# A change to a kernel

A Trainium2 kernel in raw Bass for eight cores. Each change is traced through the code before it is run; then its result is given, and at the end why.

## The inputs

From the reference program:

~~~python
D_MODEL = 1024
BATCH = 16
SEQ = 256
DEPTH = 2
DEC_BATCH = 4
DEC_SEQ = 1024
GRID_W = 64
GROUP_W = D_MODEL // 4
CONV_W = 31
CHUNK = 128
GMLP_HEADS = 4
GMLP_HD = GROUP_W // GMLP_HEADS
POOL_WINDOWS = (2, 4, 8, 16)
POOL_GROUPS = len(POOL_WINDOWS)
POOL_GW = GROUP_W // POOL_GROUPS
RET_HEADS = 4
RET_HD = GROUP_W // RET_HEADS
RET_CHUNK = 128
ROPE_BASE = 10000.0
D_FF = -(-8 * D_MODEL // (3 * 256)) * 256
IN_COLS = 11 * GROUP_W
EPS = 1e-6
F32 = jnp.float32
def setup_inputs(seed: int = 0) -> dict:
    key = jax.random.key(seed)
    ks = jax.random.split(key, 32)
    nrm = lambda k, shape, s: jax.random.normal(k, shape, F32) * s
    gam = 1.0 - 2.0 ** jnp.linspace(-5.0, -12.0, RET_HEADS, dtype=F32)
    logit = jnp.log(gam) - jnp.log1p(-gam)
    return {
        'x_prompt': nrm(ks[0], (BATCH, SEQ, D_MODEL), 1.0),
        'x_sample': nrm(ks[1], (DEC_BATCH, DEC_SEQ, D_MODEL), 1.0),
        'state_ret': nrm(ks[2], (DEC_BATCH, DEPTH, 2, RET_HEADS, RET_HD, RET_HD), 0.25),
        'c': nrm(ks[3], (DEC_BATCH, D_MODEL), 1.0),
        'c_ctx': nrm(ks[4], (D_MODEL,), 1.0),
        'w_ada': nrm(ks[5], (DEPTH, D_MODEL, 6 * D_MODEL), 0.5 * D_MODEL ** -0.5),
        'b_ada': nrm(ks[6], (DEPTH, 6 * D_MODEL), 0.02),
        'g_norm1': 1.0 + nrm(ks[7], (DEPTH, D_MODEL), 0.02),
        'g_norm2': 1.0 + nrm(ks[8], (DEPTH, D_MODEL), 0.02),
        'w_in': nrm(ks[9], (DEPTH, D_MODEL, IN_COLS), D_MODEL ** -0.5),
        'w_out': nrm(ks[10], (DEPTH, D_MODEL, D_MODEL), D_MODEL ** -0.5),
        'conv_dw': nrm(ks[11], (DEPTH, CONV_W, GROUP_W), CONV_W ** -0.5),
        'conv_b': nrm(ks[12], (DEPTH, GROUP_W), 0.02),
        'conv_ln_g': 1.0 + nrm(ks[13], (DEPTH, GROUP_W), 0.02),
        'conv_ln_b': nrm(ks[14], (DEPTH, GROUP_W), 0.02),
        'conv_pw': nrm(ks[15], (DEPTH, GROUP_W, GROUP_W), GROUP_W ** -0.5),
        'gmlp_ws': nrm(ks[16], (DEPTH, GMLP_HEADS, CHUNK, CHUNK), CHUNK ** -0.5),
        'gmlp_b': 1.0 + nrm(ks[17], (DEPTH, GMLP_HEADS, CHUNK), 0.02),
        'pool_w': nrm(ks[18], (DEPTH, POOL_GROUPS, POOL_GW, POOL_GW), POOL_GW ** -0.5),
        'pool_scale': 1.0 + nrm(ks[19], (DEPTH, GROUP_W), 0.02),
        'ret_decay': logit[None, None, :] + nrm(ks[20], (DEPTH, 2, RET_HEADS), 0.05),
        'w_ffn_in': nrm(ks[21], (DEPTH, D_MODEL, 2 * D_FF), D_MODEL ** -0.5),
        'w_ffn_out': nrm(ks[22], (DEPTH, D_FF, D_MODEL), D_FF ** -0.5),
        'g_final': 1.0 + nrm(ks[23], (D_MODEL,), 0.02),
    }
~~~

## The kernel

This version passes the check below. Parts that the changes do not touch are left out, as marked.

~~~python
import contextlib
import math
import numpy as np
import concourse.bass as bass
import concourse.mybir as mybir
from concourse.bass_utils import run_bass_kernel_spmd
F32 = mybir.dt.float32
BF16 = mybir.dt.bfloat16
ALU = mybir.AluOpType
AF = mybir.ActivationFunctionType
DEPTH = 2
DFF = 2816
EPS = 1e-6
FFN_ORDER = ([(j, half) for half in range(2) for j in range(4)] + [(j, half) for j in range(4, 22) for half in range(2)])
FIRST_MODS = (2, 3, 0, 1)
MODS = [(l, cc) for l in range(DEPTH) for cc in FIRST_MODS + tuple(range(4, 12))]
# ... lines 17 to 19 left out
NSLOT = 4
SLOTW = 4096
ACT_WORDS = 12416
ARENA_WORDS = 17792
POOL_W = (2, 4, 8, 16)
class Sig:
    def __init__(self, prog, name, step=1):
        self.sem = prog.stack.enter_context(prog.nc.semaphore(name))
        self.value = prog.counts.setdefault(name, {})
        self.final = prog.final
        self.step = step
        self.n = 0
    def mark(self, *key):
        self.n += self.step
        if self.final:
            assert self.value[key] == self.n, (key, self.n)
        else:
            assert key not in self.value, key
            self.value[key] = self.n
        return self.sem
    def at(self, *key):
        return self.value[key] if self.final else self.value.get(key, 1)
# ... lines 42 to 44 left out
class Arena:
# ... lines 46 to 53 left out
    def alloc(self, dtype, shape):
# ... lines 55 to 66 left out
        elif len(shape) == 4:
            ap = ap.rearrange("p (a b c) -> p a b c", a=shape[1], b=shape[2])
        elif len(shape) == 5:
# ... lines 70 to 111 left out
    return off, cur
SPBF_OFF, NB = _spbf_layout()
class Ring:
    def __init__(self, prog, name, tiles):
        self.tiles = tiles
        self.order = prog.counts.setdefault(name + "_order", {})
        self.final = prog.final
        self.n = 0
        self.full = Sig(prog, name + "_full")
        self.by_act = Sig(prog, name + "_by_act")
        self.by_dve = Sig(prog, name + "_by_dve")
    def take(self, e, *key):
        if not self.final:
            self.order[key] = self.n
            self.order[self.n] = key
        assert self.order[key] == self.n
        before = self.order.get(self.n - len(self.tiles))
        self.n += 1
        if before is not None:
            reader = self.by_dve if before in self.by_dve.value else self.by_act
            e.wait_ge(reader.sem, reader.at(*before))
        return self.of(*key)
    def of(self, *key):
        return self.tiles[self.order.get(key, 0) % len(self.tiles)]
# ... lines 136 to 142 stand in the diff
                 (('ada', l, 8), 3), (('ada', l, 9), 0), (('gu', l), 3), (('wo', l, 0), 0), (('wo', l, 1), 1),
                 (('ffi', l, 0), 2), (('ada', l, 10), 3), (('ffi', l, 1), 3), (('ffi', l, 2), 0), (('ada', l, 11), 1), (('ffi', l, 3), 1)]
        for jj in range(4, 11):
            if l == 0 and jj < 8:
                names.append((('ada', 1, FIRST_MODS[jj - 4]), (jj + 2) % 4))
            names.append((('ffi', l, jj), (jj + 2) % 4))
        names += [(('ffo', l, i // 8, i % 8), (1 + i) % 4) for i in range(16)]
        order += [(name, (slot + l) % 4) for name, slot in names]
    return order
def _chunk_row(name):
    kind, l = name[0], name[1]
    per_layer = {k: n // 2 for k, n, _ in CHUNK_KINDS}[kind]
    return l * per_layer + (name[-1] if len(name) > 2 else 0)
def _chunk_view(name, s):
    kind = name[0]
    if kind in ('rk', 'rq', 'gu'):
        return s.rearrange("p (kt t c) -> p kt t c", kt=8, t=4)
    if kind == 'pool':
        return s[:, 0:2048].rearrange("p (kt c) -> p kt c", kt=8)
    if kind == 'dg':
        return s[:, 0:3968].rearrange("p (k c) -> p k c", k=31)
    if kind == 'ffi':
        return s.rearrange("p (kt two c) -> p kt two c", kt=8, two=2)
    if kind == 'ffo':
        return s[:, 0:2816].rearrange("p (j c) -> p j c", j=22)
    return s.rearrange("p (kt c) -> p kt c", kt=8)
def _emit(counts, final):
    nc = bass.Bass("TRN2", target_bir_lowering=False)
    dram_in = lambda n, s: nc.dram_tensor(n, s, F32, kind="ExternalInput").ap()
# ... lines 172 to 176 left out
    d_w = {kind: dram_in("w_" + kind, [n, 128, words]) for kind, n, words in CHUNK_KINDS}
    words_of = {kind: words for kind, _, words in CHUNK_KINDS}
    d_y = nc.dram_tensor("yT", [1024, 1024], F32, kind="ExternalOutput").ap()
    d_st = nc.dram_tensor("st", [2, 128, 1024], F32, kind="ExternalOutput").ap()
    with contextlib.ExitStack() as st:
        prog = Prog(nc, st, counts, final)
        T = lambda name, shape, dt: st.enter_context(nc.sbuf_tensor(name, shape, dt))
        xT = T("xT_sb", [128, 8, 1024], F32)
        hT = T("hT", [128, 8, 1024], BF16)
        yT = T("yTm", [128, 8, 1024], BF16)
        wring = T("wring", [128, NSLOT, SLOTW], BF16)
        arena_t = T("arena", [128, ARENA_WORDS], F32)
# ... lines 189 to 198 left out
        mod_l = [T("mod%d" % i, [128, 48], F32) for i in range(2)]
# ... lines 200 to 208 left out
        ps = [st.enter_context(nc.psum_tensor("ps%d" % i, [128, 512], F32)) for i in range(8)]
        blk = st.enter_context(nc.Block())
        HS = [slice(0, 512), slice(512, 1024)]
# ... lines 212 to 227 left out
        A = Arena(arena_t, ARENA_WORDS)
# ... lines 229 to 250 left out
        acc = A.alloc(F32, [128, 2, 1024])
        A.reset()
        act = A.alloc(BF16, [128, 22, 1024])
        sgt = A.alloc(F32, [128, 2, 512])
        assert A.off <= ACT_WORDS, A.off
        A.reset()
        s_gmlp = A.alloc(F32, [128, 2, 1024])
        sg = A.alloc(BF16, [128, 2, 1024])
        raw_w = raw.rearrange("p a b c -> p (a b c)")
        sigt = raw_w.bitcast(F32).rearrange("p (a b) -> p a b", a=2)
        am = raw_w.rearrange("p (a b) -> p a b", a=2)
        kept = yT[:, 0:2, :].rearrange("p a b -> p (a b)").bitcast(F32).rearrange("p (a b) -> p a b", a=4)
        dpb = yT[:, 4:6, :]
        qd = [yT[:, t, :] for t in (2, 3, 6, 7)]
        o_sb = ntmp.rearrange("p (t h) c -> p t h c", t=2)
        ob = sqb[:, 0:4, :].rearrange("p (t h) c -> p t h c", t=2)
        rso = rs_n
        big = Ring(prog, "big", ps[0:3])
        duo = Ring(prog, "duo", ps[3:5])
        turn = Ring(prog, "turn", ps[5:7])
        solo = Ring(prog, "solo", ps[7:8])
        sp_in = Sig(prog, "sp_in", 16)
        tab_in = Sig(prog, "tab_in", 16)
        sb_in = Sig(prog, "sb_in", 16)
        rope_in = Sig(prog, "rope_in", 16)
# ... lines 276 to 284 stand in the diff
        dec_act = Sig(prog, "dec_act")
        sq_done = Sig(prog, "sq_done")
        ln_done = Sig(prog, "ln_done")
        rs_done = Sig(prog, "rs_done")
        h_done = Sig(prog, "h_done")
        o_sq = Sig(prog, "o_sq")
        rso_done = Sig(prog, "rso_done")
        s_bf = Sig(prog, "s_bf")
        c_bf = Sig(prog, "c_bf")
# ... lines 294 to 299 stand in the diff
        mask_done = Sig(prog, "mask_done")
        sq_pair = Sig(prog, "sq_pair")
        n_done = Sig(prog, "n_done")
        modA_done = Sig(prog, "modA_done")
        mod_done = Sig(prog, "mod_done")
        hbd_zero = Sig(prog, "hbd_zero")
        qd_done = Sig(prog, "qd_done")
        s_scaled = Sig(prog, "s_scaled")
        s_step = Sig(prog, "s_step")
        o_norm = Sig(prog, "o_norm")
        y_ret = Sig(prog, "y_ret")
        pad_zero = Sig(prog, "pad_zero")
        h_edge = Sig(prog, "h_edge")
        c_norm = Sig(prog, "c_norm")
        pool_d = Sig(prog, "pool_d")
        x_final = Sig(prog, "x_final")
        pool_step = Sig(prog, "pool_step")
# ... lines 317 to 322 stand in the diff
            i = chunk_no[name]
            return slot_in[slot_of[i]].sem, slot_in[slot_of[i]].at(i)
        def state_before(i):
            if i == 0:
                return Sbuf[:, 0, :]
            return Sbuf[:, 1 + i // 2 % 2, :] if i % 2 else kept[:, i // 2 - 1, :]
# ... lines 329 to 336 stand in the diff
            for kt in range(8):
                for g in range(4):
                    ins = e.matmul(prow[g * 32:(g + 1) * 32, 0:128].rearrange("p (q j) -> p q j", q=4), lhsT=silu_c[:, kt, :],
                                   rhs=wv[:, kt, :, g, :], start=(kt == 0), stop=(kt == 7), tile_position=(0, g * 32), skip_group_check=True)
            ins.then_inc(duo.full.mark('mod', l, cc), 1)
        def pe_stats(e, l, w, half):
            pst = solo.take(e, 'stats', l, w, half)
            for kt in range(0, 8, 2):
                e.wait_ge(sq_pair.sem, sq_pair.at(l, w, half, kt))
                ins = e.matmul(pst[:], lhsT=ones_bf[:], rhs=sqb[:, kt, :], start=(kt == 0), stop=(kt == 6))
            ins.then_inc(solo.full.mark('stats', l, w, half), 1)
        def pe_project(e, wv_kt, l, w, half, *key, fine=False):
            pst = big.take(e, *key)
            if not fine:
                e.wait_ge(h_done.sem, h_done.at(l, w, half, 7))
            for kt in range(8):
                if fine:
                    e.wait_ge(h_done.sem, h_done.at(l, w, half, kt))
                ins = e.matmul(pst[:], lhsT=wv_kt(kt), rhs=hT[:, kt, HS[half]], start=(kt == 0), stop=(kt == 7))
            ins.then_inc(big.full.mark(*key), 1)
        def pe_rope(e, l, u):
            s, h, half = UNITS[u]
            e.wait_ge(big.by_dve.sem, big.by_dve.at('qk', l, s, h, half))
            ps2 = duo.take(e, 'rope', l, u)
            e.matmul(ps2[:], lhsT=ident, rhs=raw[:, 0, u % 2, :], start=True, stop=False)
            e.matmul(ps2[:], lhsT=Pm, rhs=raw[:, 1, u % 2, :], start=False, stop=True).then_inc(duo.full.mark('rope', l, u), 1)
        def pe_heads(e, l):
            for u, (s, h, half) in enumerate(UNITS):
                name = ('rk', l) if s == 0 else ('rq', l)
                if half == 0 and h == 0:
                    e.wait_ge(*w_here(name))
                wv = wview(name)
                pe_project(e, lambda kt: wv[:, kt, h, :], l, 0, half, 'qk', l, s, h, half, fine=(s == 0 and h == 0))
# ... lines 370 to 375 left out
                if u in (10, 13):
                    pe_mod(e, l, 4 + (u - 10) // 3)
            pe_rope(e, l, 15)
        def pe_pool_proj(e, l):
            wv = wview(('pool', l))
            e.wait_ge(*w_here(('pool', l)))
            for ti in range(2):
                for half in range(2):
                    pe_project(e, lambda kt: wv[:, kt, ti * 128:(ti + 1) * 128], l, 0, half, 'p', l, ti, half)
        def pe_key_transpose(e, l):
            e.wait_ge(duo.by_act.sem, duo.by_act.at('rope', l, 15))
            for h in range(4):
# ... lines 388 to 390 left out
                for c in range(8):
                    cs = slice(c * 128, (c + 1) * 128)
                    ins = e.transpose(out=pT[:, cs], in_=QK[:, 0, h, cs], identity=ident)
                ins.then_inc(turn.full.mark('tp', l, h), 1)
        def pe_values(e, l):
            wv = wview(('vv', l))
            e.wait_ge(*w_here(('vv', l)))
            for c in range(8):
                pst = big.take(e, 'vv', l, c)
                for kt in range(8):
                    ins = e.matmul(pst[:], lhsT=hT[:, kt, c * 128:(c + 1) * 128], rhs=wv[:, kt, :], start=(kt == 0), stop=(kt == 7))
# ... lines 402 to 415 left out
        def pe_conv_proj(e, l):
            cv = wview(('conv', l))
            e.wait_ge(*w_here(('conv', l)))
# ... lines 419 to 427 left out
        def pe_scores(e, l, c):
            cs = slice(c * 128, (c + 1) * 128)
            ps2 = [duo.take(e, 'att', l, c, d) for d in range(2)]
            for h in range(4):
                for d in range(2):
                    r = slice(d * 64, (d + 1) * 64)
                    ins = e.matmul(ps2[d][:, h * 128:(h + 1) * 128], lhsT=QK[r, 0, h, cs], rhs=QK[r, 1, h, cs], start=True, stop=True,
                                   tile_position=(d * 64, 0))
                    if h == 3:
                        ins.then_inc(duo.full.mark('att', l, c, d), 1)
        def pe_taps(e, l, c, part):
            ti, half = (c // 2) % 2, c // 4
            if c % 2 == 0 and part == 0:
                if c < 4:
                    e.wait_ge(*w_here(('dg', l, ti)))
# ... lines 443 to 445 left out
            dg = wview(('dg', l, ti))
            k0 = (c % 2) * 16 + part * 8
# ... lines 448 to 452 left out
        def pe_read_out(e, l, c):
            cs = slice(c * 128, (c + 1) * 128)
            oc = slice((c % 4) * 128, (c % 4 + 1) * 128)
# ... lines 456 to 458 left out
            e.wait_ge(duo.by_dve.sem, duo.by_dve.at('att', l, c, 1))
            for ti in range(2):
# ... lines 461 to 463 left out
                for part in range(3):
                    for hl in range(2):
                        h = 2 * ti + hl
                        v_h = vv[:, c, 256 + h * 64:256 + (h + 1) * 64]
                        lhsT, rhs = ((Sb[:, c, h, :], qd[h][:, cs]), (v_h, am[:, c % 2, h * 128:(h + 1) * 128]),
                                     (v_h, am[:, c % 2, 512 + h * 128:512 + (h + 1) * 128]))[part]
                        ins = e.matmul(psO[hl * 64:(hl + 1) * 64, oc], lhsT=lhsT, rhs=rhs, start=(part == 0), stop=(part == 2),
# ... lines 471 to 497 left out
        def pe_attention(e, l):
            pe_scores(e, l, 0)
            for c in range(8):
                pe_taps(e, l, c, 0)
                if c == 0:
                    pe_mod(e, l, 6)
                elif c == 4:
                    pe_c_mean(e, l, 0)
                elif c == 5:
                    pe_o_mean(e, l, 1, 0)
                elif c == 6:
# ... lines 509 to 512 left out
                if c == 2:
                    pe_mod(e, l, 7)
                elif c == 3:
                    pe_mod(e, l, 8)
                elif c == 4:
                    pe_o_mean(e, l, 0, 0)
                elif c == 5:
                    pe_c_var(e, l, 0)
                elif c == 6:
                    pe_o_var(e, l, 1, 0)
                    pe_mod(e, l, 9)
                pe_read_out(e, l, c)
        def pe_gate(e, l, ti, half):
            pst = duo.take(e, 'gate', l, ti, half)
# ... lines 527 to 531 left out
            ins.then_inc(duo.full.mark('gate', l, ti, half), 1)
# ... lines 533 to 537 left out
        def pe_gated(e, l):
            gu = wview(('gu', l))
            e.wait_ge(*w_here(('gu', l)))
# ... lines 541 to 565 left out
        def pe_out_proj(e, l):
            wv = [wview(('wo', l, hh)) for hh in range(2)]
            for half in range(2):
# ... lines 569 to 572 left out
                for ct in range(8):
                    if half == 0 and ct % 4 == 0:
                        e.wait_ge(*w_here(('wo', l, ct // 4)))
                    pst = big.take(e, 'wo', l, half, ct)
                    for kt in range(8):
                        ins = e.matmul(pst[:], lhsT=wv[ct // 4][:, kt, (ct % 4) * 128:(ct % 4 + 1) * 128], rhs=yT[:, kt, HS[half]],
# ... lines 579 to 582 left out
                    elif half == 0 and ct in (5, 6):
                        pe_pw(e, l, 1, ct - 5)
                    elif half == 1 and ct == 2:
                        pe_stats(e, l, 1, 0)
                    elif half == 1 and ct == 5:
                        pe_mod(e, l, 10)
        def pe_ffn(e, l):
            for n, (j, half) in enumerate(FFN_ORDER):
                wv = wview(('ffi', l, j // 2))
                cols = slice(j % 2 * 128, (j % 2 + 1) * 128)
                if j % 2 == 0 and half == 0:
                    e.wait_ge(*w_here(('ffi', l, j // 2)))
                pe_project(e, lambda kt: wv[:, kt, 0, cols], l, 1, half, 'G', l, j, half, fine=(j == 0))
                if n == 0:
                    pe_stats(e, l, 1, 1)
                pe_project(e, lambda kt: wv[:, kt, 1, cols], l, 1, half, 'Up', l, j, half, fine=(j == 0))
                if n == 6:
                    pe_mod(e, l, 11)
                elif l == 0 and n in (11, 15, 19, 23):
                    pe_mod(e, 1, FIRST_MODS[n // 4 - 2])
            for half in range(2):
                e.wait_ge(big.by_dve.sem, big.by_dve.at('Up', l, 21, half))
                for ct in range(8):
                    wv = wview(('ffo', l, half, ct))
                    e.wait_ge(*w_here(('ffo', l, half, ct)))
                    pst = big.take(e, 'ffo', l, half, ct)
                    for j in range(22):
                        ins = e.matmul(pst[:], lhsT=wv[:, j, :], rhs=act[:, j, HS[half]], start=(j == 0), stop=(j == 21))
                    ins.then_inc(big.full.mark('ffo', l, half, ct), 1)
                    if half == 1 and ct == 0:
                        pe_stats(e, l + 1, 0, 0)
        @blk.tensor
        def tensor(e):
            e.wait_ge(const_set.sem, const_set.at())
            pe_mod(e, 0, FIRST_MODS[0])
            pe_stats(e, 0, 0, 0)
            for cc in FIRST_MODS[1:]:
                pe_mod(e, 0, cc)
            for l in range(DEPTH):
                pe_heads(e, l)
                pe_pool_proj(e, l)
                pe_key_transpose(e, l)
                pe_values(e, l)
                pe_conv_proj(e, l)
                pe_attention(e, l)
                pe_gated(e, l)
                pe_out_proj(e, l)
                pe_ffn(e, l)
            pe_stats(e, 2, 0, 1)
        def x_ready(e, l, w, half, kt):
            if l == 0 and w == 0:
                e.wait_ge(x_in[half][kt].sem, x_in[half][kt].at())
            elif w == 1:
                e.wait_ge(big.by_dve.sem, big.by_dve.at('wo', l, half, kt))
            else:
                e.wait_ge(big.by_dve.sem, big.by_dve.at('ffo', l - 1, half, kt))
        def act_sq(e, l, w, half, kt):
            x_ready(e, l, w, half, kt)
            if half:
                e.wait_ge(solo.full.sem, solo.full.at('stats', l, w, 0))
            e.activation(out=sqb[:, kt, :], in_=xT[:, kt, HS[half]], func=AF.Square).then_inc(sq_done.mark(l, w, half, kt), 1)
        def act_rs(e, l, w, half):
            e.wait_ge(solo.full.sem, solo.full.at('stats', l, w, half))
            e.activation(out=rs_n[:, half, :], in_=solo.of('stats', l, w, half)[:], func=AF.Ln, bias=EPS, scale=1.0).then_inc(
# ... lines 647 to 649 left out
        def act_shift(e, l, w, half, kt):
# ... lines 651 to 653 left out
            e.activation(out=hT[:, kt, HS[half]], in_=ntmp[:, kt % 4, :], func=AF.Identity,
# ... lines 655 to 669 left out
        def act_heads(e, l):
            for u, (s, h, half) in enumerate(UNITS):
# ... lines 672 to 676 left out
                e.wait_ge(duo.full.sem, duo.full.at('rope', l, u))
                e.activation(out=QK[:, s, h, HS[half]], in_=duo.of('rope', l, u)[:], func=AF.Copy).then_inc(
                    duo.by_act.mark('rope', l, u), 1)
# ... lines 680 to 682 left out
        def act_pool_values(e, l):
            if l == 0:
                e.wait_ge(pad_zero.sem, pad_zero.at('p'))
            for ti in range(2):
                for half in range(2):
                    e.wait_ge(big.full.sem, big.full.at('p', l, ti, half))
                    e.activation(out=pp[:, ti, 2 * half:2 * half + 2, 8:264],
                                 in_=big.of('p', l, ti, half)[:].rearrange("p (s x) -> p s x", s=2), func=AF.Copy).then_inc(
                        big.by_act.mark('p', l, ti, half), 1)
            for c in range(8):
                e.wait_ge(big.full.sem, big.full.at('vv', l, c))
                e.activation(out=vv[:, c, :], in_=big.of('vv', l, c)[:], func=AF.Copy).then_inc(big.by_act.mark('vv', l, c), 1)
        def act_state(e, l, i):
# ... lines 696 to 701 left out
            for d in range(2):
                r = slice(d * 64, (d + 1) * 64)
                c = 7 - i if d else i
                e.activation(out=Sb[r, c, :, :], in_=src[r, :].rearrange("p (h x) -> p h x", h=4), func=AF.Copy,
# ... lines 706 to 723 left out
        def act_c_bf(e, l, half):
# ... lines 725 to 727 left out
            e.activation(out=lnb[:], in_=acc[:, :, HS[half]], func=AF.Copy).then_inc(c_bf.mark(l, half), 1)
# ... lines 729 to 733 left out
        def act_o_out(e, l, ti, half):
            e.wait_ge(turn.full.sem, turn.full.at('o', l, ti, half))
            e.activation(out=o_sb[:, ti, half, :], in_=turn.of('o', l, ti, half)[:], func=AF.Copy)
            e.activation(out=ob[:, ti, half, :], in_=turn.of('o', l, ti, half)[:], func=AF.Copy).then_inc(
# ... lines 738 to 765 left out
        def act_pw(e, l, half, to):
            e.wait_ge(solo.full.sem, solo.full.at('pw', l, half, to))
            e.wait_ge(st_out.sem, st_out.at(l))
            e.activation(out=yT[:, to, HS[half]], in_=solo.of('pw', l, half, to)[:], func=AF.Copy).then_inc(
                solo.by_act.mark('pw', l, half, to), 1)
        def act_pm(e, l, ti, half):
            e.wait_ge(turn.full.sem, turn.full.at('pm', l, ti, half))
            e.activation(out=yT[:, 4 + ti, HS[half]], in_=turn.of('pm', l, ti, half)[:], func=AF.Identity,
# ... lines 774 to 807 left out
        def act_norm2_front(e, l):
            for kt in range(8):
                act_sq(e, l, 1, 0, kt)
            act_rs(e, l, 1, 0)
            for kt in range(8):
                act_shift(e, l, 1, 0, kt)
                act_sq(e, l, 1, 1, kt)
        def act_ffn(e, l):
            for n, (j, half) in enumerate(FFN_ORDER):
                if n == 0:
                    act_rs(e, l, 1, 1)
                e.wait_ge(big.full.sem, big.full.at('G', l, j, half))
                if n >= 2:
                    e.wait_ge(big.by_dve.sem, big.by_dve.at('Up', l, *FFN_ORDER[n - 2]))
                e.activation(out=sgt[:, n % 2, :], in_=big.of('G', l, j, half)[:], func=AF.Silu).then_inc(
                    big.by_act.mark('G', l, j, half), 1)
                if n < 4:
                    act_shift(e, l, 1, 1, 2 * n)
                    act_shift(e, l, 1, 1, 2 * n + 1)
            if l == 0:
                act_decay(e, 1)
            for kt in range(8):
                act_sq(e, l + 1, 0, 0, kt)
            act_rs(e, l + 1, 0, 0)
            for kt in range(8):
# ... lines 833 to 840 stand in the diff
            e.activation(out=lgcol[:], in_=SP('rdcol'), func=AF.Exp, scale=-1.0)
            e.activation(out=lgb[:], in_=SP('rdb'), func=AF.Exp, scale=-1.0).then_inc(lg_exp.mark(), 1)
            e.wait_ge(lg_exp.sem, lg_exp.at())
            e.activation(out=lgcol[:], in_=lgcol[:], func=AF.Ln, bias=1.0)
            e.activation(out=lgb[:], in_=lgb[:], func=AF.Ln, bias=1.0).then_inc(lg_ln.mark(), 1)
# ... lines 846 to 852 stand in the diff
                act_heads(e, l)
                act_pool_values(e, l)
                act_conv_gate(e, l)
                act_attention(e, l)
                act_norm2_front(e, l)
                act_ffn(e, l)
            act_rs(e, 2, 0, 1)
        def dve_mod_fin(e, l, cc):
            e.wait_ge(duo.full.sem, duo.full.at('mod', l, cc))
            i = MODS.index((l, cc))
            if i >= 2:
                e.wait_ge(mod_done.sem, mod_done.at(*MODS[i - 2]))
            e.transpose(out=mod_t[:, i % 2, :], in_=duo.of('mod', l, cc)[:, 0:128]).then_inc(duo.by_dve.mark('mod', l, cc), 1)
            e.wait_ge(duo.by_dve.sem, duo.by_dve.at('mod', l, cc))
            e.tensor_tensor(out=mod_l[l][:, cc * 4:cc * 4 + 4], in0=mod_t[:, i % 2, :].rearrange("p (q j) -> p q j", q=4)[:, :, 0],
                            in1=spc('b_fm', 48 * l + cc * 4, 4), op=ALU.add).then_inc(mod_done.mark(l, cc), 1)
            if cc in (3, 9):
                w = cc // 9
                e.wait_ge(mod_done.sem, mod_done.at(l, cc))
                e.scalar_tensor_tensor(out=modA_l[l][:, 8 * w:8 * w + 8], in0=mod_l[l][:, 8 + 24 * w:16 + 24 * w], scalar=1.0,
                                       in1=spc('g2' if w else 'g1', 8 * l, 8), op0=ALU.add, op1=ALU.mult).then_inc(
                    modA_done.mark(l, w), 1)
        def dve_pairs(e, l, w, half, *kts):
            for kt in kts:
# ... lines 877 to 892 left out
        def dve_decay(e, l):
            for d in range(2):
                for h in range(4):
                    hs = slice(h * 128, (h + 1) * 128)
# ... lines 897 to 901 left out
        def dve_heads(e, l):
            e.wait_ge(cs_in.sem, cs_in.at(l))
            for u, (s, h, half) in enumerate(UNITS):
# ... lines 905 to 914 left out
                if u in (10, 13):
                    dve_mod_fin(e, l, 4 + (u - 10) // 3)
# ... lines 917 to 945 left out
        def dve_pool_diff(e, l, ti):
            for gl, src in ((0, pA), (1, pB)):
                r = slice(gl * 64, (gl + 1) * 64)
# ... lines 949 to 995 left out
        def dve_ret_out(e, l, half):
            for ti in range(2):
                e.wait_ge(o_norm.sem, o_norm.at(l, ti, half))
                e.wait_ge(big.by_act.sem, big.by_act.at('sg', l, ti, half))
                e.tensor_tensor(out=yT[:, 6 + ti, HS[half]], in0=o_sb[:, ti, half, :], in1=sg[:, ti, HS[half]], op=ALU.mult).then_inc(
                    y_ret.mark(l, ti, half), 1)
        def dve_gate(e, l, ti, half):
            e.wait_ge(duo.full.sem, duo.full.at('gate', l, ti, half))
            e.tensor_tensor(out=s_gmlp[:, ti, HS[half]].rearrange("p (c i) -> p c i", c=4),
                            in0=duo.of('gate', l, ti, half)[:].rearrange("p (c i) -> p c i", c=4),
                            in1=spc('gb_tab', (l * 2 + ti) * 128, 128).unsqueeze(1).to_broadcast([128, 4, 128]),
                            op=ALU.add).then_inc(duo.by_dve.mark('gate', l, ti, half), 1)
        def dve_u(e, l, ti, half):
            e.wait_ge(big.full.sem, big.full.at('u', l, ti, half))
            e.wait_ge(duo.by_dve.sem, duo.by_dve.at('gate', l, ti, half))
            e.tensor_tensor(out=yT[:, 2 + ti, HS[half]], in0=big.of('u', l, ti, half)[:], in1=s_gmlp[:, ti, HS[half]], op=ALU.mult).then_inc(
                big.by_dve.mark('u', l, ti, half), 1)
        def dve_attention(e, l):
            e.wait_ge(mask_done.sem, mask_done.at(l, 'seg'))
            for c in range(8):
                for d in range(2):
                    e.wait_ge(duo.full.sem, duo.full.at('att', l, c, d))
                    e.tensor_tensor(out=am[:, c % 2, d * 512:(d + 1) * 512], in0=duo.of('att', l, c, d)[:], in1=dmaskT[:, d, :],
                                    op=ALU.mult).then_inc(duo.by_dve.mark('att', l, c, d), 1)
                if c == 0:
                    dve_mod_fin(e, l, 6)
                elif c == 1:
                    dve_pool_diff(e, l, 1)
                elif c == 3:
                    dve_mod_fin(e, l, 7)
                elif c == 4:
                    dve_mod_fin(e, l, 8)
                    dve_pool_diff(e, l, 0)
                elif c == 5:
                    dve_c_mean(e, l, 0)
                    dve_o_mean(e, l, 0, 0)
                elif c == 6:
                    dve_o_mean(e, l, 1, 0)
        def dve_gated(e, l):
            dve_c_norm(e, l, 0)
            dve_o_norm(e, l, 0)
            dve_mod_fin(e, l, 9)
# ... lines 1038 to 1049 left out
        def dve_out_proj(e, l):
            for ct in range(8):
# ... lines 1052 to 1054 left out
                elif ct == 3:
                    dve_o_norm(e, l, 1)
                elif ct == 4:
# ... lines 1058 to 1065 left out
            dve_mod_fin(e, l, 10)
# ... lines 1067 to 1071 left out
        def dve_ffn(e, l):
            for n, (j, half) in enumerate(FFN_ORDER):
                if n < 4:
                    dve_scale(e, l, 1, 1, 2 * n)
                    dve_scale(e, l, 1, 1, 2 * n + 1)
                e.wait_ge(big.full.sem, big.full.at('Up', l, j, half))
                e.wait_ge(big.by_act.sem, big.by_act.at('G', l, j, half))
                e.tensor_tensor(out=act[:, j, HS[half]], in0=big.of('Up', l, j, half)[:], in1=sgt[:, n % 2, :], op=ALU.mult).then_inc(
                    big.by_dve.mark('Up', l, j, half), 1)
                if n == 6:
                    dve_mod_fin(e, l, 11)
                elif l == 0 and n in (11, 15, 19, 23):
                    dve_mod_fin(e, 1, FIRST_MODS[n // 4 - 2])
            if l == 0:
                dve_decay(e, 1)
            for ct in range(8):
                dve_residual(e, l, 0, ct, 'ffo', 40)
                if ct % 2 and ct > 1:
                    dve_pairs(e, l + 1, 0, 0, ct - 3)
            dve_pairs(e, l + 1, 0, 0, 6)
            for ct in range(8):
                dve_residual(e, l, 1, ct, 'ffo', 40)
                if ct in (6, 7):
                    dve_pairs(e, l + 1, 0, 1, *((0, 2) if ct == 6 else (4, 6)))
                for kt in {1: (0, 1), 2: (2, 3), 3: (4, 5), 4: (6, 7)}.get(ct, ()):
                    if l == 0:
# ... lines 1098 to 1103 stand in the diff
            e.memset(ones_bf[:], 1.0 / 1024.0)
            e.memset(ones256[:], 1.0 / 256.0)
            e.memset(hbd[:], 0.0).then_inc(hbd_zero.mark(), 1)
            e.wait_ge(hbd_zero.sem, hbd_zero.at())
            e.memset(hbd[0:64, 0:64], 1.0 / 64.0)
            e.memset(hbd[64:128, 64:128], 1.0 / 64.0).then_inc(const_set.mark(), 1)
            e.memset(hcp[:], 0.0).then_inc(pad_zero.mark('h'), 1)
            e.memset(pp[:], 0.0).then_inc(pad_zero.mark('p'), 1)
            e.wait_ge(sp_in.sem, sp_in.at())
            e.wait_ge(lg_ln.sem, lg_ln.at())
            e.tensor_scalar(out=lgcol[:], in0=lgcol[:], scalar1=-1.0, scalar2=None, op0=ALU.mult)
# ... lines 1115 to 1124 stand in the diff
                dve_heads(e, l)
                dve_keys_queries(e, l)
                dve_conv_gate(e, l)
                dve_attention(e, l)
                dve_gated(e, l)
                dve_out_proj(e, l)
                dve_ffn(e, l)
            for kt in range(8):
                dve_final(e, 1, kt)
        def chunk_read(name):
            kind, l = name[0], name[1]
            if kind == 'ada':
                return duo.full.sem, duo.full.at('mod', l, name[2])
            last = {'rk': lambda: ('qk', l, 0, 3, 1), 'rq': lambda: ('qk', l, 1, 3, 1), 'pool': lambda: ('p', l, 1, 1),
                    'vv': lambda: ('vv', l, 7), 'conv': lambda: ('a1', l, 1, 1), 'dg': lambda: ('conv', l, name[2], 1),
                    'gu': lambda: ('u', l, 1, 1), 'wo': lambda: ('wo', l, 1, 4 * name[2] + 3),
                    'ffi': lambda: ('Up', l, 2 * name[2] + 1, 1), 'ffo': lambda: ('ffo', l) + name[2:]}[kind]()
            return big.full.sem, big.full.at(*last)
        def pool_load(e, i):
            name = chunks[i]
            n = words_of[name[0]]
# ... lines 1146 to 1151 stand in the diff
            e.wait_ge(big.by_act.sem, big.by_act.at('p', l, 1, 1))
            for ti in range(2):
                e.tensor_scalar(out=pp[:, ti, 1:4, 0:8], in0=pp[:, ti, 0:3, 256:264], scalar1=flag, scalar2=None,
                                op0=ALU.mult).then_inc(pool_step.mark(l, ti, 'e0'), 1)
                e.tensor_scalar(out=pp[:, ti, 0:3, 264:272], in0=pp[:, ti, 1:4, 8:16], scalar1=flag, scalar2=None,
                                op0=ALU.mult).then_inc(pool_step.mark(l, ti, 'e1'), 1)
        def pool_windows(e, l, ti):
            if ti:
                pool_edges(e, l)
            pv = pp[:, ti]
            if ti:
                e.wait_ge(pool_step.sem, pool_step.at(l, 1, 'e1'))
            else:
                e.wait_ge(pool_d.sem, pool_d.at(l, 1, 1))
            e.tensor_tensor(out=pA[:, :, 1:272], in0=pv[:, :, 1:272], in1=pv[:, :, 0:271], op=ALU.add).then_inc(
                pool_step.mark(l, ti, 2), 1)
            e.wait_ge(pool_step.sem, pool_step.at(l, ti, 2))
            e.tensor_tensor(out=pB[:, :, 2:271], in0=pA[:, :, 1:270], in1=pA[:, :, 3:272], op=ALU.add).then_inc(
                pool_step.mark(l, ti, 4), 1)
            e.wait_ge(pool_step.sem, pool_step.at(l, ti, 4))
            if ti:
                e.tensor_tensor(out=pA[:, :, 4:269], in0=pB[:, :, 2:267], in1=pB[:, :, 6:271], op=ALU.add).then_inc(
                    pool_step.mark(l, ti, 8), 1)
                e.wait_ge(pool_step.sem, pool_step.at(l, ti, 8))
                e.tensor_tensor(out=pB[:, :, 8:264], in0=pA[:, :, 4:260], in1=pA[:, :, 12:268], op=ALU.add).then_inc(
                    pool_step.mark(l, ti, 16), 1)
                e.wait_ge(pool_step.sem, pool_step.at(l, ti, 16))
            for gl, src in ((0, pA), (1, pB)):
                r = slice(gl * 64, (gl + 1) * 64)
                for side in range(2):
                    x = slice(8 + 248 * side, 16 + 248 * side)
                    ins = e.tensor_tensor(out=src[r, :, x], in0=src[r, :, x], in1=edge_tab[r, ti, :, side, :], op=ALU.mult)
                ins.then_inc(pool_step.mark(l, ti, 'edge', gl), 1)
        @blk.gpsimd
        def gpsimd(e):
# ... lines 1187 to 1198 stand in the diff
                if i in windows_after:
                    pool_windows(e, *windows_after[i])
        @blk.sync
        def sync(e):
            small_cols = SP32_OFF['gb_tab'][0]
            e.dma_start(out=sp[:, 0:small_cols], in_=d_sp[:, 0:small_cols]).then_inc(sp_in.mark(), 16)
            xTd = d_x.rearrange("(kt p) t -> p kt t", p=128)
# ... lines 1206 to 1212 stand in the diff
                e.dma_start(out=cs_t, in_=d_tabs.rearrange("p (a b) -> p a b", a=2)).then_inc(cs_in.mark(l), 16)
                if l == 0:
                    for kt in range(8):
                        e.dma_start(out=xT[:, kt, HS[1]], in_=xTd[:, kt, HS[1]]).then_inc(x_in[1][kt].mark(), 16)
                if l:
                    e.wait_ge(big.full.sem, big.full.at('ffo', l - 1, 1, 7))
                e.dma_start(out=Sbuf[:, 0, :], in_=d_s0[:, l, :]).then_inc(s0_in.mark(l), 16)
                for i in (1, 3, 5, 7):
                    e.wait_ge(*step_done(l, i))
                e.dma_start(out=d_st[l].rearrange("p (a b) -> p a b", a=4), in_=kept).then_inc(st_out.mark(l), 16)
            yTd = d_y.rearrange("(kt p) t -> p kt t", p=128)
            for half in range(2):
                for kt in range(8):
                    e.wait_ge(x_final.sem, x_final.at(half, kt))
                    e.dma_start(out=yTd[:, kt, HS[half]], in_=xT[:, kt, HS[half]]).then_inc(y_out.mark(half, kt), 16)
            e.wait_ge(st_out.sem, st_out.at(DEPTH - 1))
            e.wait_ge(y_out.sem, y_out.at(1, 7))
    return nc
def build_program():
    counts = {}
    _emit(counts, final=False)
    return _emit(counts, final=True)
def _lay_out_weights(inp):
    f32 = np.float32
    ada = np.asarray(inp['w_ada'], f32).reshape(2, 8, 128, 12, 512).transpose(0, 3, 2, 1, 4)
    win = np.asarray(inp['w_in'], f32).reshape(2, 8, 128, 2816).transpose(0, 2, 1, 3)
    ret = win[..., 1280:].reshape(2, 128, 8, 6, 4, 64)
    wo = np.asarray(inp['w_out'], f32).reshape(2, 8, 128, 2, 512).transpose(0, 3, 2, 1, 4)
    ffi = np.asarray(inp['w_ffn_in'], f32).reshape(2, 8, 128, 2, 11, 256).transpose(0, 4, 2, 1, 3, 5)
    ffo = np.asarray(inp['w_ffn_out'], f32).reshape(2, 22, 128, 8, 128).transpose(0, 3, 2, 1, 4)
    dw = np.asarray(inp['conv_dw'], f32).reshape(2, 31, 2, 128)
    dg = np.zeros((2, 2, 128, 31, 128), f32)
    p = np.arange(128)
    dg[:, :, p, :, p] = dw.transpose(3, 0, 2, 1)
    parts = dict(ada=ada, rk=ret[:, :, :, (1, 3)].transpose(0, 1, 2, 4, 3, 5), rq=ret[:, :, :, (0, 2)].transpose(0, 1, 2, 4, 3, 5),
# ... lines 1248 to 1339 left out
    for core in range(8):
# ... lines 1341 to 1367 left out
def kernel(**inputs):
# ... lines 1369 to 1377 left out
    for core in range(4):
        y_prompt[4 * core:4 * core + 4] = np.asarray(r[core]['yT']).T.reshape(4, 256, 1024)
# ... lines 1380 to 1382 left out
    for core in range(4, 8):
        y_sample[core - 4] = np.asarray(r[core]['yT']).T
    return (y_prompt, y_sample, new_state)
~~~

## The check

Each version is built for the chip and then run in the instruction-level simulator with its race detector on. The run must end, and the outputs must be finite and agree with the reference within bounds. A version can fail by a data race, a semaphore race, a deadlock, NaN or inf, wrong values, a read of memory that it has not written, or a refusal by the build. The simulator fills memory that was never written with NaN and refuses most reads of bytes that still belong to an earlier tile. The race detector takes semaphore waits and drains, with what follows from them, as order. Queue order serves between TensorE's matmuls and transposes, except in the row-tile case below; on another engine it does not order a compute instruction's write after an earlier compute instruction's read, whatever the distance. It also counts as data races, when nothing orders them, two engines on one PSUM bank and 32-partition quadrant, reads included; two matmuls from different row tiles of one tiling mode into one bank and quadrant; and two Pool instructions in which different Q7 cores both read or both write the same 16 partitions, the cores being counted from each operand's start partition. A wait on an engine's compute instruction covers its earlier compute instructions. Most reads of SBUF or PSUM bytes last written under another tensor's name are refused, padding included.

## Change 1, to the kernel above

~~~diff
--- before.py
+++ after.py
@@ -136,7 +136,7 @@
 CHUNK_KINDS = (('ada', 24, 4096), ('rk', 2, 4096), ('rq', 2, 4096), ('pool', 2, 2048), ('vv', 2, 4096), ('conv', 2, 4096),
                ('dg', 4, 3968), ('gu', 2, 4096), ('wo', 4, 4096), ('ffi', 22, 4096), ('ffo', 16, 2816))
 def _chunk_order():
-    order = [(('ada', 0, cc), s) for s, cc in enumerate(FIRST_MODS)]
+    order = []
     for l in range(DEPTH):
         names = [(('rk', l), 0), (('rq', l), 1), (('ada', l, 4), 2), (('ada', l, 5), 3), (('pool', l), 2), (('vv', l), 3),
                  (('conv', l), 0), (('dg', l, 0), 1), (('dg', l, 1), 2), (('ada', l, 6), 3), (('ada', l, 7), 0),
@@ -276,9 +276,11 @@
         x_in = [[Sig(prog, "x_in%d_%d" % (half, kt), 16) for kt in range(8)] for half in range(2)]
         cs_in = Sig(prog, "cs_in", 16)
         s0_in = Sig(prog, "s0_in", 16)
+        f_in = [[Sig(prog, "f_in%d_%d" % (i, part), 16) for part in range(2)] for i in range(4)]
         slot_in = [Sig(prog, "slot_in%d" % s, 16) for s in range(NSLOT)]
         st_out = Sig(prog, "st_out", 16)
         y_out = Sig(prog, "y_out", 16)
+        f_act = Sig(prog, "f_act")
         silu_done = Sig(prog, "silu_done")
         lg_exp = Sig(prog, "lg_exp")
         lg_ln = Sig(prog, "lg_ln")
@@ -294,6 +296,7 @@
         c_sq = Sig(prog, "c_sq")
         rsc_done = Sig(prog, "rsc_done")
         hs_done = Sig(prog, "hs_done")
+        f_dve = Sig(prog, "f_dve")
         const_set = Sig(prog, "const_set")
         lg_done = Sig(prog, "lg_done")
         lg128_done = Sig(prog, "lg128_done")
@@ -317,6 +320,13 @@
         chunks = [name for name, _ in _chunk_order()]
         slot_of = [slot for _, slot in _chunk_order()]
         chunk_no = {name: i for i, name in enumerate(chunks)}
+        arena_bf = arena_t[:, 8192:12288].bitcast(BF16)
+        first_f = [t.rearrange("p (kt c) -> p kt c", kt=8) for t in (
+            arena_t[:, 0:4096], arena_t[:, 4096:8192], yT.rearrange("p a b -> p (a b)").bitcast(F32),
+            hT.rearrange("p a b -> p (a b)").bitcast(F32))]
+        first_b = [t.rearrange("p (kt c) -> p kt c", kt=8) for t in (
+            arena_bf[:, 0:4096], arena_bf[:, 4096:8192], wring[:, 3, :], wring[:, 2, :])]
+        KT = [slice(0, 4), slice(4, 8)]
         def wview(name):
             return _chunk_view(name, wring[:, slot_of[chunk_no[name]], :])
         def w_here(name):
@@ -329,8 +339,15 @@
         def step_done(l, i):
             return (turn.by_dve.sem, turn.by_dve.at('U', l, i // 2)) if i % 2 else (s_step.sem, s_step.at(l, i))
         def pe_mod(e, l, cc):
-            wv = wview(('ada', l, cc)).rearrange("p kt (q g j) -> p kt q g j", q=4, g=4)
-            e.wait_ge(*w_here(('ada', l, cc)))
+            if l == 0 and cc < 4:
+                i = FIRST_MODS.index(cc)
+                wv = first_b[i]
+                e.wait_ge(f_dve.sem, f_dve.at(i))
+                e.wait_ge(f_act.sem, f_act.at(i))
+            else:
+                wv = wview(('ada', l, cc))
+                e.wait_ge(*w_here(('ada', l, cc)))
+            wv = wv.rearrange("p kt (q g j) -> p kt q g j", q=4, g=4)
             if (l, cc) == (0, FIRST_MODS[0]):
                 e.wait_ge(silu_done.sem, silu_done.at())
             prow = duo.take(e, 'mod', l, cc)
@@ -833,8 +850,15 @@
                 if l == 0:
                     act_shift(e, 1, 0, 0, kt)
                 act_sq(e, l + 1, 0, 1, kt)
+        def act_first(e, i):
+            e.wait_ge(f_in[i][1].sem, f_in[i][1].at())
+            e.activation(out=first_b[i][:, KT[1]], in_=first_f[i][:, KT[1]], func=AF.Copy).then_inc(f_act.mark(i), 1)
         @blk.scalar
         def scalar(e):
+            for i in range(4):
+                for part in range(2):
+                    e.dma_start(out=first_f[i][:, KT[part]], in_=d_w['ada'][_chunk_row(('ada', 0, FIRST_MODS[i]))][:, part * 2048:(part + 1) * 2048],
+                                max_dma_last_dim=8192).then_inc(f_in[i][part].mark(), 16)
             e.wait_ge(sp_in.sem, sp_in.at())
             e.wait_ge(const_set.sem, const_set.at())
             e.activation(out=silu_c[:, :, 0], in_=SP('cvec'), func=AF.Silu).then_inc(silu_done.mark(), 1)
@@ -846,7 +870,10 @@
             for kt in range(8):
                 act_sq(e, 0, 0, 0, kt)
             act_rs(e, 0, 0, 0)
+            act_first(e, 0)
             act_decay(e, 0)
+            for i in (1, 2, 3):
+                act_first(e, i)
             for kt in range(8):
                 act_shift(e, 0, 0, 0, kt)
             for l in range(DEPTH):
@@ -1098,6 +1125,9 @@
                         dve_scale(e, 1, 0, 0, kt)
                     else:
                         dve_final(e, 0, kt)
+        def dve_first(e, i):
+            e.wait_ge(f_in[i][0].sem, f_in[i][0].at())
+            e.tensor_copy(out=first_b[i][:, KT[0]], in_=first_f[i][:, KT[0]]).then_inc(f_dve.mark(i), 1)
         @blk.vector
         def vector(e):
             e.memset(silu_c[:], 0.0)
@@ -1115,10 +1145,16 @@
             e.tensor_scalar(out=lgb[:], in0=lgb[:], scalar1=-1.0, scalar2=None, op0=ALU.mult).then_inc(lg_done.mark(), 1)
             e.wait_ge(lg_done.sem, lg_done.at())
             e.tensor_scalar(out=lg128[:], in0=lgcol[:], scalar1=128.0, scalar2=None, op0=ALU.mult).then_inc(lg128_done.mark(), 1)
+            dve_first(e, 0)
             dve_pairs(e, 0, 0, 0, 0, 2, 4, 6)
+            dve_first(e, 1)
             dve_decay(e, 0)
-            for cc in FIRST_MODS:
-                dve_mod_fin(e, 0, cc)
+            dve_mod_fin(e, 0, FIRST_MODS[0])
+            dve_first(e, 2)
+            dve_mod_fin(e, 0, FIRST_MODS[1])
+            dve_first(e, 3)
+            dve_mod_fin(e, 0, FIRST_MODS[2])
+            dve_mod_fin(e, 0, FIRST_MODS[3])
             for kt in range(8):
                 dve_scale(e, 0, 0, 0, kt)
             for l in range(DEPTH):
@@ -1146,6 +1182,8 @@
             before = [k for k in range(i) if slot_of[k] == slot_of[i]]
             if before:
                 e.wait_ge(*chunk_read(chunks[before[-1]]))
+            elif chunks[i][0] == 'ada':
+                e.wait_ge(duo.full.sem, duo.full.at('mod', 0, FIRST_MODS[3]))
             e.dma_start(out=wring[:, slot_of[i], 0:n], in_=d_w[name[0]][_chunk_row(name)], max_dma_last_dim=8192).then_inc(
                 slot_in[slot_of[i]].mark(i), 16)
         def pool_edges(e, l):
@@ -1187,12 +1225,12 @@
             windows_after = {chunk_no[('dg' if ti else 'ada', l, 1 if ti else 8)]: (l, ti) for l in range(DEPTH) for ti in range(2)}
             rope_cols = SPBF_OFF['ident'][0]
             for i in range(len(chunks)):
-                if i == 1:
-                    e.wait_ge(x_in[0][4].sem, x_in[0][4].at())
+                if i == 0:
+                    e.wait_ge(f_in[1][1].sem, f_in[1][1].at())
                 elif chunks[i] == ('rq', 0):
                     e.wait_ge(x_in[1][4].sem, x_in[1][4].at())
                 pool_load(e, i)
-                if i == 3:
+                if i == 0:
                     e.dma_start(out=sb[:, rope_cols:NB], in_=d_bf[:, rope_cols:NB]).then_inc(rope_in.mark(), 16)
                 elif chunks[i] == ('rq', 0):
                     e.dma_start(out=sb[:, 0:rope_cols], in_=d_bf[:, 0:rope_cols]).then_inc(sb_in.mark(), 16)
@@ -1206,7 +1244,7 @@
             for kt in range(8):
                 e.dma_start(out=xT[:, kt, HS[0]], in_=xTd[:, kt, HS[0]]).then_inc(x_in[0][kt].mark(), 16)
             e.dma_start(out=sp[:, small_cols:NS], in_=d_sp[:, small_cols:NS]).then_inc(tab_in.mark(), 16)
-            e.wait_ge(*w_here(('ada', 0, FIRST_MODS[3])))
+            e.wait_ge(f_in[3][1].sem, f_in[3][1].at())
             for l in range(DEPTH):
                 if l:
                     e.wait_ge(hs_done.sem, hs_done.at(l - 1, 1, 1))
~~~

### Trace

1. The diff, hunk by hunk.
   - `_chunk_order` drops the four `('ada', 0, FIRST_MODS)` chunks, so `chunks[0]` becomes `('rk', 0)` in `wring` slot 0.
   - New `f_in` (4 by 2 DMA signals), `f_act` and `f_dve`.
   - New views: `first_f` over arena words 0:8192, `yT` and `hT`. `first_b` covers arena words 8192:12288 as bf16, then `wring` slots 3 and 2.
   - `pe_mod` waits on `f_dve.at(i)` and `f_act.at(i)` for the first four, otherwise on `w_here`.
   - `act_first`, and eight DMAs at the head of the ACT queue.
   - ACT: `act_first(e, 0)` after `act_rs(e, 0, 0, 0)`, then 1 to 3 after `act_decay`.
   - `dve_first`, interleaved with `dve_pairs`, `dve_decay` and `dve_mod_fin`.
   - `pool_load` gains a wait for a first 'ada' use of a slot. The Pool and Sync gates now name `f_in`.

2. Shapes and legality. Each stage holds 4096 fp32 words per partition: `yT` and `hT` are 8*1024 bf16 = 16384 bytes, and the arena pieces are 4096 words. Each DMA brings 2048 words, which is `KT` 0:4 or 4:8 of 512 columns. The DMAs are fp32 to fp32 and issue from ACT, so no cast is asked of a hardware-generated DMA. The casts are a VectorE `tensor_copy` and a ScalarE Copy, SBUF to SBUF. These are legal.

3. Do the arena stages meet the memsets of `hcp` and `pp`? The arena layout lines are left out. The pads are zeroed once while `act` plus `sgt` fill 11264 + 1024 = 12288 words in layer 0, so pads that must stay zero in layer 1 cannot lie under 0:12288. The stages end at 12288, so nothing printed shows an overlap.

4. Is `hT` rewritten too early? `act_first(e, 3)` reads kt 4 to 7 on ACT and `act_shift` later writes `hT` on ACT; queue order does not serve there. The chain would be `f_act` 4 to PE, `duo.full` of mod (0, 1) to `dve_mod_fin`, then `dve_scale`. `act_shift` reads the `ntmp` that scale supplies, though its wait lines are left out. The same chain covers DVE's reads of `hT` 0 to 3 and the stages in `yT`. Nothing printed opens it.

5. `wring` slots 2 and 3 hold `first_b[3]` and `first_b[2]`. The first chunk users are `('ada', 0, 4)` and `('ada', 0, 5)`, i = 2 and 3, with an empty `before`. The new `elif` makes both wait on `duo.full` of mod (0, FIRST_MODS[3]), the last of the four PE groups. Slots 0 and 1 take `rk` and `rq` and have no earlier user. This closes.

6. Do the waits of PE, ACT and DVE at the start admit an order? The `tensor` block is not touched by the diff. It runs `e.wait_ge(const_set.sem, const_set.at())`, then `pe_mod(e, 0, FIRST_MODS[0])`, then `pe_stats(e, 0, 0, 0)`, then the other three mods.

   With l = 0 and cc = 2, i = 0. `pe_mod` waits `f_dve.at(0)`, which is value 1, then `f_act.at(0)`, which is value 1, before any of its matmuls.

   DVE reaches `dve_first(e, 0)` after its memsets, `sp_in`, `lg_ln` and `lg_done`. That needs ACT's Exp and Ln, which come before the squares, and the DMA `f_in[0][0]`. So `f_dve` reaches 1.

7. Who brings `f_act` to 1? Only `act_first(e, 0)`, through `.then_inc(f_act.mark(i), 1)`. On ACT the printed order is the eight DMA starts, silu, Exp and Ln, the eight `act_sq(e, 0, 0, 0, kt)`, `act_rs(e, 0, 0, 0)`, then `act_first(e, 0)`.

   The squares wait only for `x_in[0][kt]` when half is 0, so they run. `act_rs` begins with `e.wait_ge(solo.full.sem, solo.full.at('stats', l, w, half))`. For (0, 0, 0) this is the first mark on `solo.full`, value 1.

8. Who brings `solo.full` to 1? `pe_stats(e, 0, 0, 0)`, through `ins.then_inc(solo.full.mark('stats', l, w, half), 1)`. In `tensor` it stands after `pe_mod(e, 0, FIRST_MODS[0])`. The skill's overview of the architecture says that each engine has its own instruction stream and program counter and that engines meet only through semaphores, so PE does not step past an unmet wait to reach the statistics.

   The cycle is therefore: PE holds at `f_act >= 1` inside its first mod. ACT holds at `solo.full >= 1` inside `act_rs`, ahead of the copy that would increment `f_act`. Both semaphores are at 0.

9. Could another increment free either side? `f_act` is marked only in `act_first`. Every earlier `solo.full` mark would have to come from PE code that precedes `pe_stats(e, 0, 0, 0)`, and there is only the one `pe_mod`, which marks `duo.full`. The left-out lines of `act_rs` come after its opening wait, so they cannot loosen it.

   Before the change the first mod waited on `w_here`, a Pool-issued DMA independent of ACT's statistics, so the PE order was harmless then. DVE's part does not help: `dve_pairs` can finish, but `dve_decay` then waits on `dec_act`, which ACT raises only in `act_decay`, behind `act_rs`.

10. The remaining gates. Pool waits on `f_in[1][1]` and Sync on `f_in[3][1]`, both raised by DMAs at the head of the ACT queue with no wait before them. These pass and leave the cycle as it is. `rope_in` merely moves to follow chunk 0.

11. The memory aliases show no open access in the printed lines. The wait cycle between PE's first `pe_mod` and ACT's `act_rs` depends on no timing and comes up at the very start of the run, before any output. It is certain on every schedule and ranks above anything the left-out layout could hold. The forecast is that PE and ACT stop waiting on each other and the run does not end.

Verdict before the run: it deadlocks (chance of passing: 3 in 100).

### Result

The version failed with a data race.

~~~text
RaceCondition: Single-core race (core 0)
WRITE(arena) without proper synchronization with prior op WRITE(arena) which is DVE instruction #17, but this WRITE is only synchronized with DVE instructions through #0. The current op is SDMA packets on HWDGE queue of SP (qSPDynamicHW) engines 0,1,2,3,4,5,6,7,8,9,10,11,12,13,14,15 (#19 on engine 0).
Prior Instruction I-7076 : DVE TensorCopy out=[dt.bfloat16@arena_set+20480:[[35584, 128], [1, 2048]]] in=[dt.float32@arena_set+4096:[[17792, 128], [1, 2048]]]  update:S[f_dve]++1
Current Instruction I-8558 :  SP DMACopy out=[dt.float32@arena_set+10368:[[17792, 128], [1, 256]]] in=[dt.float32@s0_set:[[512, 128], [1, 256]]] queue=qSPDynamicHW mode=Copy oob_is_err=True cce_op=AluOpType.bypass single_packet=False ant_dge_precooked=True  update:S[s0_in]+=16
~~~

## Trying a fix

The prior write is `dve_first(e, 1)`: its input is `first_f[1]` at word 4096, its bf16 output at 20480 is `first_b[1]`, and its 2048 elements cover words 10240 to 11264. The current write is Sync's load of `Sbuf[:, 0, :]` in layer 0, words 10368 to 10624. Sync waits only for `f_in[3][1]`, a DMA, so neither DVE's copy nor PE's read is ordered before it. The change put `first_b` there. A repair that leaves the stage there must hold this load until PE has read it; a wait on `duo.full` of the last first mod covers every stage and delays no load of `xT`. The race stopped the run before the wait cycle of steps 6 to 9 could, so `act_first(e, 0)` must also precede `act_rs(e, 0, 0, 0)`.

~~~diff
--- before.py
+++ after.py
@@ -870,6 +870,6 @@
             for kt in range(8):
                 act_sq(e, 0, 0, 0, kt)
+            act_first(e, 0)
             act_rs(e, 0, 0, 0)
-            act_first(e, 0)
             act_decay(e, 0)
             for i in (1, 2, 3):
@@ -1255,4 +1255,6 @@
                 if l:
                     e.wait_ge(big.full.sem, big.full.at('ffo', l - 1, 1, 7))
+                else:
+                    e.wait_ge(duo.full.sem, duo.full.at('mod', 0, FIRST_MODS[3]))
                 e.dma_start(out=Sbuf[:, 0, :], in_=d_s0[:, l, :]).then_inc(s0_in.mark(l), 16)
                 for i in (1, 3, 5, 7):
~~~

PE's last first mod follows `f_dve` and `f_act` and all reads of `first_b`, so the load of `Sbuf` is ordered after both. With the copy ahead of `act_rs`, PE can finish its first mod and reach `pe_stats`. No counts change, and Sync holds back nothing that the first mods need. The remaining risk is another overlap in the left-out layout or scratch of `dve_decay`, which seems small. Chance of passing: 82 in 100.

The patched version passed the check.

The run confirms that the patch's two edits together pass the check; neither was tested alone, and the patched version was not run on a chip. The wait cures the race. It asks for more than this load needs: `FIRST_MODS[1]` already covers `first_b[1]`. "must also precede" is too strong, since `pe_stats(e, 0, 0, 0)` ahead of PE's first `pe_mod` would also break the cycle. The patch gives up `act_rs` running ahead of the first copy.

## Why change 1 failed

By the check, two writes to the same bytes, TensorE's own matmuls apart, need a wait or an explicit drain between them, and the wait for `f_in[3][1]` shows neither DVE's cast nor PE's read. Before the change no early stage used the arena, so layer 0 needed no such wait. The wait cycle is broken when one side makes its increment ahead of its own wait.

A chip is exposed too: by the Trainium skill's architecture overview, unsynchronised access is a real hazard. The state could be overwritten by weights, or staged weights by the state.

The trace in hindsight. Step 10 stopped at the Sync gate: "These pass and leave the cycle as it is". It did not follow what Sync issues once `f_in[3][1]` passes. Step 3 asked only about the `hcp` and `pp` pads, and step 11 then said that no access was open.

The printed code gave the clue. For l > 0 the load of `Sbuf[:, 0, :]` waits on the last `'ffo'` matmul, which reads `act`. That suggests that `Sbuf` shares arena words with `act`, 0:11264, all of which the new stages cover. At l = 0 nothing waits for the staged data's use.

The wait cycle of steps 6 to 9 stands in the printed lines, but no run shows it, since the race stopped this one. The patched version does not have it. Step 11 was wrong to rank it first: while PE and ACT wait on each other, Sync and DVE run on and meet the race.

To carry over. When early staging borrows a shared buffer, list every later writer of it, DMA queues included, and check that its first-layer trip is ordered after the staged data's writes and reads. A wait guarded by `if l:` can mark such a writer.
